# A change to a kernel

A Trainium2 kernel in Tile for eight cores. Each change is traced through the code before it is run; then its result is given, and at the end why.

## The inputs

From the reference program:

~~~python
D_MODEL = 1024
BATCH = 1
SEQ = 1024
DEPTH = 2
N_A = DEPTH // 2
N_B = DEPTH - N_A
HEAD_DIM = 64
MIX_WIDTH = D_MODEL
MEM_LEN = 256
MEM_HEADS = 4
MEM_WIDTH = MEM_HEADS * HEAD_DIM
MAIN_WIDTH = MIX_WIDTH - MEM_WIDTH
POOL_WINDOWS = (2, 4, 8, 16)
POOL_GROUPS = len(POOL_WINDOWS)
POOL_GROUP_DIM = MAIN_WIDTH // POOL_GROUPS
SWA_Q_HEADS = MAIN_WIDTH // HEAD_DIM
SWA_KV_HEADS = 4
SWA_GROUP = SWA_Q_HEADS // SWA_KV_HEADS
KV_WIDTH = 2 * SWA_KV_HEADS * HEAD_DIM
MEM_KV_WIDTH = 2 * MEM_WIDTH
WINDOW = 128
BLOCK = 128
D_FF = 4 * D_MODEL
EPS = 1e-6
kernel_name = "yoco_pool_swa_sink_hybrid"
_drawn_inputs = setup_float32
def setup_float32(seed: int = 0) -> dict:
    key = jax.random.key(0)
    ks = jax.random.split(key, 20)
    f32 = jnp.float32
    def nrm(k, shape, scale):
        return jax.random.normal(k, shape, f32) * scale
    def gain(k, shape):
        return 1.0 + 0.02 * jax.random.normal(k, shape, f32)
    return {
        "x": nrm(ks[0], (BATCH, SEQ, D_MODEL), 1.0),
        "mem": nrm(ks[1], (BATCH, MEM_LEN, D_MODEL), 1.0),
        "norm_mix": gain(ks[2], (DEPTH, D_MODEL)),
        "w_in": nrm(ks[3], (DEPTH, D_MODEL, MIX_WIDTH), D_MODEL ** -0.5),
        "pool_w": nrm(ks[4], (N_A, POOL_GROUPS, POOL_GROUP_DIM, POOL_GROUP_DIM), POOL_GROUP_DIM ** -0.5),
        "pool_scale": gain(ks[5], (N_A, MAIN_WIDTH)),
        "kv_norm": gain(ks[6], (D_MODEL,)),
        "w_kv": nrm(ks[7], (D_MODEL, KV_WIDTH), D_MODEL ** -0.5),
        "k_norm": gain(ks[8], (HEAD_DIM,)),
        "q_norm": gain(ks[9], (N_B, HEAD_DIM)),
        "sinks": nrm(ks[10], (N_B, SWA_Q_HEADS), 0.5),
        "mem_norm": gain(ks[11], (DEPTH, D_MODEL)),
        "w_mem_kv": nrm(ks[12], (DEPTH, D_MODEL, MEM_KV_WIDTH), D_MODEL ** -0.5),
        "mem_q_norm": gain(ks[13], (DEPTH, HEAD_DIM)),
        "mem_k_norm": gain(ks[14], (DEPTH, HEAD_DIM)),
        "w_out": nrm(ks[15], (DEPTH, MIX_WIDTH, D_MODEL), MIX_WIDTH ** -0.5),
        "norm_mlp": gain(ks[16], (DEPTH, D_MODEL)),
        "w_up": nrm(ks[17], (DEPTH, D_MODEL, D_FF), D_MODEL ** -0.5),
        "w_down": nrm(ks[18], (DEPTH, D_FF, D_MODEL), D_FF ** -0.5),
    }
def setup_float32(seed=0):
    import zlib
    import numpy as np
    out = dict(_drawn_inputs(seed))
    spreads = {}
    factors = {'norm_mix': 3.985,
     'pool_scale': 4.198,
     'kv_norm': 8.0,
     'k_norm': 8.0,
     'q_norm': 8.0,
     'sinks': 200.0,
     'mem_norm': 8.0,
     'mem_q_norm': 8.0,
     'mem_k_norm': 8.0,
     'norm_mlp': 2.696}
    for name, (base, spread) in spreads.items():
        noise = np.random.default_rng([zlib.crc32(name.encode()), seed]).standard_normal(out[name].shape)
        drawn = base * np.exp(spread * noise) if base else spread * noise
        out[name] = __import__('jax').numpy.asarray(drawn.astype(out[name].dtype))
    for name, factor in factors.items():
        out[name] = (out[name] * factor).astype(out[name].dtype)
    return out
def setup_inputs():
    return {k: jnp.asarray(v).astype(jnp.bfloat16) for k, v in setup_float32(0).items()}
~~~

## The kernel

This version passes the check below. Parts that the changes do not touch are left out, as marked.

~~~python
from contextlib import ExitStack
from concourse import bass, mybir
from concourse.libnrt import PhysicalAddress
from concourse.replica_groups import get_dma_mask_from_physical, logical_to_physical_core_id
F32 = mybir.dt.float32
F16 = mybir.dt.float16
BF = mybir.dt.bfloat16
ACT = mybir.ActivationFunctionType
OP = mybir.AluOpType
AX = mybir.AxisListType
EPS = 1e-6
NEG = -1.0e30
def input_shard_spec():
    return {
        "w_up": (None, None, "hbm"),
        "w_down": (None, "hbm", None),
        "pool_w": (None, "hbm", None, None),
        "pool_scale": (None, "hbm"),
        "sinks": (None, "hbm"),
    }
def kernel(tc, ins, outs):
    with ExitStack() as es:
        _body(tc, ins, outs, es)
def _body(tc, ins, outs, es):
    nc = tc.nc
    pe, dve, act, gp, sp = nc.tensor, nc.vector, nc.scalar, nc.gpsimd, nc.sync
    out = outs[0]
    cst = es.enter_context(tc.sbuf_pool(name="cst", bufs=1))
    wts = es.enter_context(tc.sbuf_pool(name="wts", bufs=1))
    per = es.enter_context(tc.sbuf_pool(name="per", bufs=1))
    wk = es.enter_context(tc.sbuf_pool(name="wk", bufs=2))
    ps = es.enter_context(tc.psum_pool(name="ps", bufs=2))
    def mm_ps(name):
        return ps.tile([128, 512], F32, name=name, tag="mm", bufs=4)
    def at_ps(name):
        return ps.tile([128, 512], F32, name=name, tag="at", bufs=2)
    def tr_ps(name):
        return ps.tile([128, 8, 128], F16, name=name, tag="tr", bufs=2)
# ... lines 39 to 250 stand in the diff
            for arm in tc.SwitchCoreId([mybir.EngineType.Pool], n=128):
                L = arm.logical
# ... lines 253 to 263 stand in the diff
            for arm in tc.SwitchCoreId([mybir.EngineType.Pool], n=128):
                L = arm.logical
                base, r = L - L % 8, L % 8
                tgt = logical_to_physical_core_id(base)
                pa = PhysicalAddress.from_phys(tgt)
                if r >= 2:
                    hf = r % 2
                    cc.remote_dma(gat[b][:, r // 2 - 1, 512 * hf:512 * hf + 512], src[:, 512 * hf:512 * hf + 512],
                                  remote_sem=cc.sems[i], pid=pa.pnc, routing_id=pa.rid,
                                  dma_engine_mask=get_dma_mask_from_physical(arm.pa.phys, tgt))
                if r == 0:
                    tot = sum(get_dma_mask_from_physical(logical_to_physical_core_id(base + q), tgt).bit_count()
                              for q in range(2, 8))
                    cc.wait_inc(cc.sems[i], tot, acquire=[gat[b][:]])
# ... lines 278 to 284 stand in the diff
            dve.tensor_scalar(out=xn[0:n, :], in0=src, scalar1=rs[0:n, :], scalar2=None, op0=OP.mult)
            return xn
        def transposed(xn, n, outs_):
            tp = tr_ps("tp")
            for c in range(8):
                pe.transpose(tp[:, c, 0:n], xn[0:n, 128 * c:128 * c + 128], ident[0:n, 0:n])
            for dst, g0 in outs_:
                dve.tensor_tensor(out=dst, in0=tp[:, :, 0:n], in1=gb(g0, n), op=OP.mult)
        def proj_T(dst_ps, wfn, xT, tsl):
            for c in range(8):
                pe.matmul(dst_ps, wfn(c), xT[:, c, tsl], start=(c == 0), stop=(c == 7))
        def key_norm(kps, n, col, dst):
            sq = wk.tile([128, 256], BF, name="ksq", tag="ksq")
            act.activation(out=sq[:, 0:n], in_=kps, func=ACT.Square)
            ms = at_ps("ms")
            pe.matmul(ms[:, 0:n], bdo[:], sq[:, 0:n], start=True, stop=True)
            rk = wk.tile([128, 256], F32, name="rk", tag="rk")
            rsqrt(rk[:, 0:n], ms[:, 0:n])
            for a in range(2):
                pr = slice(64 * a, 64 * a + 64)
                dve.scalar_tensor_tensor(out=dst[pr, a, :], in0=kps[pr], scalar=kg[pr, col:col + 1],
                                         in1=rk[pr, 0:n], op0=OP.mult, op1=OP.mult)
        def halves(ap):
            return ap.rearrange("p (x y) -> p x y", y=64)[:, ::3, :]
        memT = [per.tile([128, 8, 256], F16, name=f"memT{l}") for l in range(2)]
        def mem_prep():
            for c in range(2):
                xn = norm_rows(mem_sb[c][:], 128, "m")
                transposed(xn, 128, [(memT[l][:, :, 128 * c:128 * c + 128], G_MEM[l]) for l in range(2)])
        def mem_kv(l):
            kp = mm_ps("mk_ps")
            proj_T(kp[:, 0:256], lambda c: wmk[l][:, c, 0, :], memT[l], slice(0, 256))
            key_norm(kp[:, 0:256], 256, l, mkp[l])
            vp = mm_ps("mv_ps")
            for mc in range(2):
                for c in range(8):
                    pe.matmul(vp[:, 128 * mc:128 * mc + 128], memT[l][:, c, 128 * mc:128 * mc + 128],
                              wmk[l][:, c, 1, :], start=(c == 0), stop=(c == 7))
                act.copy(out=halves(mvp[l][:, mc, :]),
                         in_=vp[:, 128 * mc:128 * mc + 128].rearrange("p (a y) -> p a y", a=2))
        def q_stats(qps, dst_ps, col):
            qT = wk.tile([128, 128], F16, name="qT", tag="qT", bufs=10)
            act.copy(out=qT[:], in_=qps)
            sq = wk.tile([128, 128], BF, name="qsq", tag="qsq", bufs=4)
            act.activation(out=sq[:], in_=qps, func=ACT.Square)
            pe.matmul(dst_ps[:, col:col + 2], sq[:], hones[:], start=True, stop=True)
            return qT
        def q_rstd(st_ps, n):
            rq = wk.tile([128, 8], F32, name="rq", tag="rq", bufs=4)
            rsqrt(rq[:, 0:n], st_ps[:, 0:n])
# ... lines 335 to 349 left out
        def mem_attn(l, qT, rq, dst):
            s = at_ps("ms_ps")
            pe.matmul(s[:], qT[:], mkp[l][:].rearrange("p a m -> p (a m)"), start=True, stop=True)
            s3 = s[:].rearrange("p (a m) -> p a m", a=2)
            mx = wk.tile([128, 2], F32, name="mmx", tag="mmx")
            dve.tensor_reduce(out=mx[:], in_=s3, axis=AX.X, op=OP.max)
            nb = wk.tile([128, 2], F32, name="mnb", tag="mnb")
            dve.scalar_tensor_tensor(out=nb[:], in0=mx[:], scalar=-1.0, in1=rq, op0=OP.mult, op1=OP.mult)
            e = wk.tile([128, 2, 256], F16, name="me", tag="me")
            sm = wk.tile([128, 2], F32, name="msm", tag="msm")
            for a in range(2):
                act.activation(out=e[:, a, :], in_=s3[:, a, :], func=ACT.Exp, scale=rq[:, a:a + 1],
                               bias=nb[:, a:a + 1], accum_out=sm[:, a:a + 1])
            r = wk.tile([128, 2], F32, name="mr", tag="mr")
            dve.reciprocal(out=r[:], in_=sm[:])
            for a in range(2):
                dve.tensor_scalar(out=e[:, a, :], in0=e[:, a, :], scalar1=r[:, a:a + 1], scalar2=None, op0=OP.mult)
            pv(lambda a, c: e[:, a, 128 * c:128 * c + 128],
               lambda c, a: mvp[l][:, c, 128 * a:128 * a + 128], dst)
        def swa(b, qTs, rq, xT):
            sb = wk.tile([128, 6, 256], F32, name="sb", tag="sb", bufs=1)
            for i in range(3):
                s = at_ps("ss_ps")
                for k in range(2):
                    pe.matmul(s[:, 256 * k:256 * k + 256], qTs[i][:], kvp[b + k][:, 0:256], start=True, stop=True)
                s4 = s[:].rearrange("p (k a m) -> p a k m", k=2, a=2)
                for a in range(2):
                    h = 2 * i + a
                    dve.scalar_tensor_tensor(out=sb[:, h, :].rearrange("p (k m) -> p k m", k=2), in0=s4[:, a],
                                             scalar=rq[:, h:h + 1], in1=bias[:, h], op0=OP.mult, op1=OP.add)
            mx = wk.tile([128, 6], F32, name="smx", tag="smx")
            dve.tensor_reduce(out=mx[:], in_=sb[:], axis=AX.X, op=OP.max)
            dve.tensor_tensor(out=mx[:], in0=mx[:], in1=sinkf, op=OP.max)
            ng = wk.tile([128, 6], F32, name="sng", tag="sng")
            dve.tensor_scalar(out=ng[:], in0=mx[:], scalar1=-1.0, scalar2=None, op0=OP.mult)
            es_ = wk.tile([128, 6], F32, name="ses", tag="ses")
            dve.tensor_tensor(out=es_[:], in0=sinkf, in1=ng[:], op=OP.add)
            act.activation(out=es_[:], in_=es_[:], func=ACT.Exp)
            e = wk.tile([128, 6, 256], F16, name="se", tag="se", bufs=1)
            sm = wk.tile([128, 6], F32, name="ssm", tag="ssm")
            for h in range(6):
                act.activation(out=e[:, h, :], in_=sb[:, h, :], func=ACT.Exp, bias=ng[:, h:h + 1],
                               accum_out=sm[:, h:h + 1])
            dve.tensor_tensor(out=sm[:], in0=sm[:], in1=es_[:], op=OP.add)
            dve.reciprocal(out=sm[:], in_=sm[:])
            for h in range(6):
                dve.tensor_scalar(out=e[:, h, :], in0=e[:, h, :], scalar1=sm[:, h:h + 1], scalar2=None, op0=OP.mult)
            for i in range(3):
                pv(lambda a, c: e[:, 2 * i + a, 128 * c:128 * c + 128],
                   lambda c, a: kvp[b + c][:, 256 + 128 * a:384 + 128 * a], xT[:, i, :])
        h = [per.tile([128, 1024], F32, name=f"h{b}") for b in range(2)]
        def partial_out(b, nk, lfn, rfn, key, base):
# ... lines 402 to 416 stand in the diff
        xT_ = [per.tile([128, 8, 128], F16, name=f"xTa{b}") for b in range(2)]
        xK_ = [per.tile([128, 8, 128], F16, name=f"xTk{b}", tag=f"xk{b}") for b in range(2)]
        aT_ = [per.tile([128, 4, 128], F16, name=f"aT{b}") for b in range(2)]
        def mlp_up(l, b):
            xn = norm_rows(h[b][:], 128, "u")
            transposed(xn, 128, [(xT_[b][:], G_MLP[l])])
            for i in range(4):
# ... lines 424 to 430 stand in the diff
                dve.tensor_tensor(out=zT[b][:, 4 * i:4 * i + 4, :].rearrange("p m t -> p (m t)"),
# ... lines 432 to 438 stand in the diff
        st0 = {}
        for b in (1, 0):
            xn = norm_rows(xs[b][:], 128, "x")
            transposed(xn, 128, [(xT_[b][:], G_MIX[0])])
        xn = norm_rows(xh[:], 16, "h")
        transposed(xn, 16, [(xhT[:], G_MIX[0])])
        mem_prep()
        for b in (1, 0):
            up = mm_ps("u_ps")
            for c in range(8):
                pe.matmul(up[:, 0:384], xT_[b][:, c, :], wi[0][:, c, :], start=(c == 0), stop=(c == 7))
            act.copy(out=u[b][:], in_=up[:, 0:384])
            qp = mm_ps("q_ps")
            proj_T(qp[:, 0:128], lambda c: wq[0][:, c, :], xT_[b], slice(0, 128))
            qT = q_stats(qp[:, 0:128], qp[:, 256:264], 0)
            st0[b] = (qT, q_rstd(qp[:, 256:264], 2))
        up = mm_ps("uh_ps")
        for c in range(8):
            pe.matmul(up[0:16, 0:384], xhT[:, c, :], wi[0][:, c, :], start=(c == 0), stop=(c == 7))
        act.copy(out=uh[:], in_=up[0:16, 0:384])
        mem_kv(0)
        def pool_mix(b):
            d = mm_ps("d_ps")
            own = (pow0, pow1)[b]
            spec = ((0, 0, 0, 1), (128, 1, 0, 2), (384, 2, 1, 1))
            for col, ck, j0, nj in spec:
                dst = d[:, col:col + 128 * nj]
                pe.matmul(dst, u[b][:, 128 * ck:128 * ck + 128],
                          own[:, j0:j0 + nj, :].rearrange("p j t -> p (j t)"), start=True, stop=False)
                if b == 1:
                    pe.matmul(dst, u[0][:, 128 * ck:128 * ck + 128],
                              ppr1[:, j0:j0 + nj, :].rearrange("p j t -> p (j t)"), start=False, stop=True)
                else:
                    pe.matmul(dst, uh[:, 128 * ck:128 * ck + 128],
                              ppr0[:, j0:j0 + nj, :].rearrange("p j t -> p (j t)"), start=False, stop=True)
            dT = wk.tile([128, 4, 128], F16, name="dT", tag="dT")
            act.copy(out=dT[:].rearrange("p s t -> p (s t)"), in_=d[:])
            mx = mm_ps("mx_ps")
            for oc, ks in enumerate(((0, 1), (0, 1, 2, 3), (2, 3))):
                for i, k in enumerate(ks):
                    pe.matmul(mx[:, 128 * oc:128 * oc + 128], wb[:, k, 128 * oc:128 * oc + 128], dT[:, k, :],
                              start=(i == 0), stop=(i == len(ks) - 1))
            dve.tensor_tensor(out=aT_[b][:, 0:3, :], in0=mx[:, 0:384].rearrange("p (c t) -> p c t", c=3),
                              in1=gb(G_PS, 128, 3), op=OP.mult)
        for b in (1, 0):
            pool_mix(b)
            qT, rq = st0[b]
# ... lines 486 to 491 stand in the diff
        wkv = wts.tile([128, 8, 2, 128], BF, name="wkv", tag="wmk0")
        load_pair_cols(wkv, ins["w_kv"])
        load_wi(1)
        load_wo(1)
        load_up(1)
        for b in (1, 0):
            mlp_down(0, b, f"d_{b}")
        load_down(1)
        st1 = {}
        for b in (1, 0):
            finish_sum(b, f"d_{b}")
            xn = norm_rows(h[b][:], 128, "y")
            transposed(xn, 128, [(xK_[b][:], G_KV), (xT_[b][:], G_MIX[1])])
            kp = mm_ps("kv_ps")
            proj_T(kp[:, 0:128], lambda c: wkv[:, c, 0, :], xK_[b], slice(0, 128))
            for c in range(8):
                pe.matmul(kp[:, 128:256], xK_[b][:, c, :], wkv[:, c, 1, :], start=(c == 0), stop=(c == 7))
            dst = kvp[b + 1]
# ... lines 510 to 516 stand in the diff
            for i in range(4):
                if i < 3:
                    proj_T(qp[:, 128 * i:128 * i + 128],
                           lambda c: wi[1][:, c, 128 * i:128 * i + 128],
                           xT_[b], slice(0, 128))
                else:
                    proj_T(qp[:, 384:512], lambda c: wq[1][:, c, :], xT_[b], slice(0, 128))
                qTs.append(q_stats(qp[:, 128 * i:128 * i + 128], stp, 2 * i))
            st1[b] = (qTs, q_rstd(stp, 8))
        for b in (1, 0):
            qTs, rq = st1[b]
            mem_attn(1, qTs[3], rq[:, 6:8], aT_[b][:, 3, :])
            swa(b, qTs, rq, aT_[b])
            if b == 1:
                dve.tensor_scalar(out=bias[:, :, 0], in0=bias[:, :, 0], scalar1=fm[:], scalar2=None, op0=OP.add)
            out_proj(1, b, aT_[b], f"o_{b}", h[b][:])
        for b in (1, 0):
            finish_sum(b, f"o_{b}")
            mlp_up(1, b)
# ... lines 536 to 542 stand in the diff
                r0 = 256 * (g + 1) + 128 * b
                (sp, act)[g % 2].dma_start(out=out[0, r0:r0 + 128, :], in_=gat[b][:, g, :])
~~~

## The check

Each version is built for the chip and then run in the instruction-level simulator with its race detector on. The run must end, and the outputs must be finite and agree with the reference within bounds. A version can fail by a data race, a semaphore race, a deadlock, NaN or inf, wrong values, a read of memory that it has not written, or a refusal by the build. The simulator fills memory that was never written with NaN and refuses most reads of bytes that still belong to an earlier tile. Tile gives a tile its slot at its first write; tiles of one tag take their slots in the order in which the code first writes them, while other ready work may be reordered; a deadlock over slots is found when the kernel is built. The race detector takes semaphore waits and drains, with what follows from them, as order. Queue order serves between TensorE's matmuls and transposes, except in the row-tile case below; on another engine it does not order a compute instruction's write after an earlier compute instruction's read, whatever the distance. It also counts as data races, when nothing orders them, two engines on one PSUM bank and 32-partition quadrant, reads included; two matmuls from different row tiles of one tiling mode into one bank and quadrant; and two Pool instructions in which different Q7 cores both read or both write the same 16 partitions, the cores being counted from each operand's start partition. A wait on an engine's compute instruction covers its earlier compute instructions. Most reads of SBUF or PSUM bytes last written under another tensor's name are refused, padding included.

## Change 1, to the kernel above

~~~diff
--- before.py
+++ after.py
@@ -39,212 +39,222 @@
     pid = nc.partition_id()
     t_ = pid % 2
     g_ = pid // 2
-    recvs = {k: per.tile([128, 1024], F16, name=f"rc_{k}") for k in
-             ("o_1", "o_0", "d_1", "d_0")}
+    recvs = {(k, b, n): per.tile([128, 512], F16, name=f"rc_{k}{b}{n}") for k in "od" for b in (1, 0) for n in (0, 1)}
     kvp = [per.tile([128, 512], F16, name=f"kvp{i}") for i in range(3)]
     gat = [per.tile([128, 3, 1024], BF, name=f"gat{b}") for b in range(2)]
-    act.preload_act_table_set("natural_log_exp_and_others")
-    eps = cst.tile([128, 1], F32, name="eps")
-    gp.memset(eps[:], EPS)
-    def rsqrt(out_, ms):
-        p = out_.shape[0]
-        act.activation(out=out_, in_=ms, func=ACT.Ln, bias=eps[0:p, :])
-        act.activation(out=out_, in_=out_, func=ACT.Exp, scale=-0.5)
-    xs = [per.tile([128, 1024], BF, name=f"x{b}", tag=f"xk{b}") for b in range(2)]
-    xh = per.tile([16, 1024], BF, name="xh", tag="fin0")
-    mem_sb = [per.tile([128, 1024], BF, name=f"mem{c}", tag=f"z{c}") for c in range(2)]
-    x = ins["x"]
-    for b in (1, 0):
-        sp.dma_start(out=xs[b][:], in_=x[0, bass.ds(g_ * 256 + 128 * b, 128), :])
-    sp.dma_start(out=xh[:], in_=x[0, bass.ds((g_ * 256 + 1008) % 1024, 16), :])
-    GN = 67
-    grow = cst.tile([GN, 128], BF, name="grow")
-    gp.memset(grow[:], 0.0)
-    def row8(r, name, l=None):
-        src = ins[name][l] if l is not None else ins[name][:]
-        return src.rearrange("(c p) -> c p", p=128)
-    act.dma_start(out=grow[0:16, :], in_=ins["norm_mix"][:, :].rearrange("l (c p) -> (l c) p", p=128))
-    act.dma_start(out=grow[16:32, :], in_=ins["mem_norm"][:, :].rearrange("l (c p) -> (l c) p", p=128))
-    for i, c0 in enumerate((0, 64)):
-        act.dma_start(out=grow[57:59, c0:c0 + 64], in_=ins["mem_q_norm"][:, :])
-        act.dma_start(out=grow[59:61, c0:c0 + 64], in_=ins["mem_k_norm"][:, :])
-        act.dma_start(out=grow[61:62, c0:c0 + 64], in_=ins["q_norm"][:, :])
-        act.dma_start(out=grow[62:63, c0:c0 + 64], in_=ins["k_norm"][:].rearrange("(a c) -> a c", a=1))
-    act.dma_start(out=grow[63:66, :], in_=ins["pool_scale"][0].rearrange("(c p) -> c p", p=128))
-    act.dma_start(out=grow[32:48, :], in_=ins["norm_mlp"][:, :].rearrange("l (c p) -> (l c) p", p=128))
-    act.dma_start(out=grow[48:56, :], in_=ins["kv_norm"][:].rearrange("(c p) -> c p", p=128))
-    G_MIX, G_MEM, G_MLP, G_KV = (0, 8), (16, 24), (32, 40), 48
-    G_MQ, G_MK, G_Q, G_K, G_PS = 57, 59, 61, 62, 63
-    sink_raw = cst.tile([128, 6], BF, name="sink_raw")
-    act.dma_start(out=sink_raw[:], in_=ins["sinks"][0:1, :].to_broadcast([128, 6]))
-    wi = [wts.tile([128, 8, 384], BF, name="wi0", tag="wi"), None]
-    wq = [wts.tile([128, 8, 128], BF, name="wq0", tag="wq"), None]
-    wmk = [wts.tile([128, 8, 2, 128], BF, name="wmk0", tag="wmk0"), wts.tile([128, 8, 2, 128], BF, name="wmk1")]
-    wo = [wts.tile([128, 4, 1024], BF, name="wo0", tag="wo"), None]
-    wb = wts.tile([128, 4, 384], BF, name="wb")
-    gp.memset(wb[:], 0.0)
-    def load_wi(l):
-        v = ins["w_in"][l].rearrange("(c p) n -> p c n", p=128)
-        if l == 0:
-            sp.dma_start(out=wi[l][:], in_=v[:, :, bass.ds(t_ * 384, 384)])
-        else:
-            wi[1] = wts.tile([128, 8, 384], BF, name="wi1", tag="wi")
-            wq[1] = wts.tile([128, 8, 128], BF, name="wq1", tag="wq")
+    NX = 21
+    slot = [0]
+    with tc.collective(replica_groups=[list(range(8))],
+                       shared_outs=[*[r[:] for r in recvs.values()], kvp[0][:], *[q[:] for q in gat]],
+                       sems=NX) as cc:
+        act.preload_act_table_set("natural_log_exp_and_others")
+        eps = cst.tile([128, 1], F32, name="eps")
+        gp.memset(eps[:], EPS)
+        def rsqrt(out_, ms):
+            p = out_.shape[0]
+            act.activation(out=out_, in_=ms, func=ACT.Ln, bias=eps[0:p, :])
+            act.activation(out=out_, in_=out_, func=ACT.Exp, scale=-0.5)
+        xs = [per.tile([128, 1024], BF, name=f"x{b}", tag=f"xk{b}") for b in range(2)]
+        xh = per.tile([16, 1024], BF, name="xh", tag="fin0")
+        mem_sb = [per.tile([128, 1024], BF, name=f"mem{c}", tag=f"z{c}") for c in range(2)]
+        x = ins["x"]
+        for b in (1, 0):
+            sp.dma_start(out=xs[b][:], in_=x[0, bass.ds(g_ * 256 + 128 * b, 128), :])
+        sp.dma_start(out=xh[:], in_=x[0, bass.ds((g_ * 256 + 1008) % 1024, 16), :])
+        grow = cst.tile([32, 128], BF, name="grow")
+        grow2 = cst.tile([70, 128], BF, name="grow2")
+        G_MIX, G_MEM = (0, 8), (16, 24)
+        G_MLP, G_KV, G_PS, G_MQ, G_MK, G_Q, G_K = (32, 40), 48, 56, 96, 98, 100, 101
+        act.dma_start(out=grow[0:16, :], in_=ins["norm_mix"][:, :].rearrange("l (c p) -> (l c) p", p=128))
+        act.dma_start(out=grow[16:32, :], in_=ins["mem_norm"][:, :].rearrange("l (c p) -> (l c) p", p=128))
+        gp.memset(grow2[0:64, :], 0.0)
+        gp.dma_start(out=grow2[64:66, 0:64], in_=ins["mem_q_norm"][:, :])
+        gp.dma_start(out=grow2[66:68, 0:64], in_=ins["mem_k_norm"][:, :])
+        gp.dma_start(out=grow2[68:69, 0:64], in_=ins["q_norm"][:, :])
+        gp.dma_start(out=grow2[69:70, 0:64], in_=ins["k_norm"][:].rearrange("(a c) -> a c", a=1))
+        gp.dma_start(out=grow2[24:27, :], in_=ins["pool_scale"][0].rearrange("(c p) -> c p", p=128))
+        gp.dma_start(out=grow2[0:16, :], in_=ins["norm_mlp"][:, :].rearrange("l (c p) -> (l c) p", p=128))
+        gp.dma_start(out=grow2[16:24, :], in_=ins["kv_norm"][:].rearrange("(c p) -> c p", p=128))
+        sink_raw = cst.tile([128, 6], BF, name="sink_raw")
+        gp.dma_start(out=sink_raw[:], in_=ins["sinks"][0:1, :].to_broadcast([128, 6]))
+        dve.tensor_copy(out=grow2[64:70, 64:128], in_=grow2[64:70, 0:64])
+        wi = [wts.tile([128, 8, 384], BF, name="wi0", tag="wi"), None]
+        wq = [wts.tile([128, 8, 128], BF, name="wq0", tag="wq"), None]
+        wmk = [wts.tile([128, 8, 2, 128], BF, name="wmk0", tag="wmk0"), wts.tile([128, 8, 2, 128], BF, name="wmk1")]
+        wo = [wts.tile([128, 4, 1024], BF, name="wo0", tag="wo"), None]
+        wb = wts.tile([128, 4, 384], BF, name="wb")
+        gp.memset(wb[:], 0.0)
+        inflight = []
+        ahead = [8]
+        def load(out_, in_):
+            depth = ahead[0]
+            d = sp.dma_start(out=out_, in_=in_)
+            inflight.append(d)
+            if len(inflight) > depth:
+                tc.add_manual_dep(d.ins, inflight[-1 - depth].ins.name,
+                                  mybir.DependencyInfo(mybir.DependencyClass.Sync, mybir.DependencyReason.DATA),
+                                  reason="bounded queue ahead of the exchanges")
+        def load_wi(l):
+            v = ins["w_in"][l].rearrange("(c p) n -> p c n", p=128)
+            if l == 0:
+                load(wi[l][:], v[:, :, bass.ds(t_ * 384, 384)])
+            else:
+                wi[1] = wts.tile([128, 8, 384], BF, name="wi1", tag="wi")
+                wq[1] = wts.tile([128, 8, 128], BF, name="wq1", tag="wq")
+                for i in range(3):
+                    for a in range(2):
+                        load(wi[1][:, :, 128 * i + 64 * a:128 * i + 64 * a + 64], v[:, :, bass.ds(t_ * 384 + 192 * a + 64 * i, 64)])
+            load(wq[l][:], v[:, :, bass.ds(t_ * 128 + 768, 128)])
+        def load_pair_cols(dst, src):
+            v = src.rearrange("(c p) n -> p c n", p=128)
+            for a in range(2):
+                load(dst[:, :, a, :], v[:, :, bass.ds(t_ * 128 + 256 * a, 128)])
+        def load_wo(l):
+            v = ins["w_out"][l]
+            if l == 1:
+                wo[1] = wts.tile([128, 4, 1024], BF, name="wo1", tag="wo")
+            if l == 0:
+                load(wo[l][:, 0:3, :], v[bass.ds(t_ * 384, 384), :].rearrange("(c p) n -> p c n", p=128))
+            else:
+                for a in range(2):
+                    load(wo[l][64 * a:64 * a + 64, 0:3, :], v[bass.ds(t_ * 384 + 192 * a, 192), :].rearrange("(c p) n -> p c n", p=64))
+            load(wo[l][:, 3, :], v[bass.ds(t_ * 128 + 768, 128), :])
+        wu = [[None] * 8, [None] * 8]
+        wd = [[None] * 8, [None] * 8]
+        def load_up(l):
+            v = ins["w_up"][l].rearrange("(c p) n -> p c n", p=128)
+            for i in range(8):
+                wu[l][i] = wts.tile([128, 8, 256], BF, name=f"wu{l}_{i}", tag=f"wu{i}")
+                load(wu[l][i][:], v[:, :, 256 * i:256 * i + 256])
+        def load_down(l):
+            v = ins["w_down"][l].rearrange("(i c p) n -> i p c n", p=128, c=2)
+            for i in range(8):
+                wd[l][i] = wts.tile([128, 2, 1024], BF, name=f"wd{l}_{i}", tag=f"wd{i}")
+                load(wd[l][i][:], v[i])
+        load_wi(0)
+        for c in range(2):
+            load(mem_sb[c][:], ins["mem"][0, 128 * c:128 * c + 128, :])
+        load_pair_cols(wmk[0], ins["w_mem_kv"][0])
+        pw = ins["pool_w"][0]
+        load(wb[:, 0, 0:192], pw[0, 0:128, :])
+        load(wb[0:64, 1, 0:192], pw[0, 128:192, :])
+        load(wb[64:128, 2, 192:384], pw[1, 0:64, :])
+        load(wb[:, 3, 192:384], pw[1, 64:192, :])
+        load_wo(0)
+        ahead[0] = 3
+        load_up(0)
+        load_down(0)
+        load_pair_cols(wmk[1], ins["w_mem_kv"][1])
+        ident = cst.tile([128, 128], F16, name="ident")
+        gp.memset(ident[:], 1.0)
+        gp.affine_select(out=ident[:], in_=ident[:], pattern=[[-1, 128]], compare_op=OP.is_equal, fill=0.0,
+                         base=0, channel_multiplier=1)
+        identb = cst.tile([128, 128], BF, name="identb")
+        dve.tensor_copy(out=identb[:], in_=ident[:])
+        bdo = cst.tile([128, 128], BF, name="bdo")
+        gp.memset(bdo[:], 0.0)
+        gp.memset(bdo[0:64, 0:64], 1.0 / 64)
+        gp.memset(bdo[64:128, 64:128], 1.0 / 64)
+        hones = cst.tile([128, 2], BF, name="hones")
+        gp.memset(hones[:], 0.0)
+        gp.memset(hones[0:64, 0:1], 1.0 / 64)
+        gp.memset(hones[64:128, 1:2], 1.0 / 64)
+        ids = cst.tile([128, 8], F32, name="ids")
+        gp.iota(ids[:], [[1, 8]], base=0, channel_multiplier=0, allow_small_or_imprecise_dtypes=True)
+        idf = cst.tile([128, 1], F32, name="idf")
+        dve.tensor_copy(out=idf[:], in_=ids[:, bass.ds(pid, 1)])
+        tf = cst.tile([128, 1], F32, name="tf")
+        par = cst.tile([128, 4, 2], F32, name="par")
+        gp.iota(par[:], [[0, 4], [1, 2]], base=0, channel_multiplier=0, allow_small_or_imprecise_dtypes=True)
+        dve.tensor_copy(out=tf[:], in_=par[:].rearrange("p a b -> p (a b)")[:, bass.ds(pid, 1)])
+        ng0 = cst.tile([128, 1], F32, name="ng0")
+        dve.tensor_scalar(out=ng0[:], in0=idf[:], scalar1=2.0, scalar2=None, op0=OP.is_ge)
+        fm = cst.tile([128, 1], F32, name="fm")
+        dve.tensor_scalar(out=fm[:], in0=ng0[:], scalar1=-NEG, scalar2=NEG, op0=OP.mult, op1=OP.add)
+        sfac = cst.tile([128, 1], F32, name="sfac")
+        dve.tensor_scalar(out=sfac[:], in0=tf[:], scalar1=15.0 / 16, scalar2=-1.0, op0=OP.mult, op1=OP.add)
+        wj = cst.tile([128, 2], F32, name="wj")
+        dve.tensor_scalar(out=wj[:, 0:1], in0=tf[:], scalar1=6.0, scalar2=2.0, op0=OP.mult, op1=OP.add)
+        dve.tensor_scalar(out=wj[:, 1:2], in0=tf[:], scalar1=12.0, scalar2=4.0, op0=OP.mult, op1=OP.add)
+        rwj = cst.tile([128, 2], F32, name="rwj")
+        dve.reciprocal(out=rwj[:], in_=wj[:])
+        tmp = wk.tile([128, 1536], F32, name="tmp", tag="sb", bufs=1)
+        tmps = [tmp[:, 128 * i:128 * i + 128] for i in range(12)]
+        dio = tmps[0]
+        gp.iota(dio, [[1, 128]], base=0, channel_multiplier=-1, allow_small_or_imprecise_dtypes=True)
+        tok1 = tmps[1]
+        gp.iota(tok1, [[1, 128]], base=1, channel_multiplier=0, allow_small_or_imprecise_dtypes=True)
+        pow1 = cst.tile([128, 2, 128], F16, name="pow1")
+        pow0 = cst.tile([128, 2, 128], F16, name="pow0")
+        ppr1 = cst.tile([128, 2, 128], F16, name="ppr1")
+        ppr0 = cst.tile([16, 2, 128], F16, name="ppr0")
+        ge0 = tmps[2]
+        dve.tensor_scalar(out=ge0, in0=dio, scalar1=0.0, scalar2=None, op0=OP.is_ge)
+        for j in range(2):
+            band = tmps[3 + j]
+            dve.scalar_tensor_tensor(out=band, in0=dio, scalar=wj[:, j:j + 1], in1=ge0,
+                                     op0=OP.is_lt, op1=OP.mult)
+            dve.scalar_tensor_tensor(out=pow1[:, j, :], in0=band, scalar=rwj[:, j:j + 1], in1=ident[:],
+                                     op0=OP.mult, op1=OP.subtract)
+            cnt = tmps[5 + j]
+            dve.tensor_scalar(out=cnt, in0=tok1, scalar1=wj[:, j:j + 1], scalar2=wj[:, j:j + 1],
+                              op0=OP.min, op1=OP.subtract)
+            big = cst.tile([128, 1], F32, name=f"big{j}")
+            dve.tensor_scalar(out=big[:], in0=ng0[:], scalar1=-1.0, scalar2=1.0, op0=OP.mult, op1=OP.add)
+            dve.tensor_scalar(out=cnt, in0=cnt, scalar1=big[:], scalar2=wj[:, j:j + 1], op0=OP.mult, op1=OP.add)
+            dve.reciprocal(out=cnt, in_=cnt)
+            dve.tensor_tensor(out=cnt, in0=cnt, in1=band, op=OP.mult)
+            dve.tensor_tensor(out=pow0[:, j, :], in0=cnt, in1=ident[:], op=OP.subtract)
+            wm = cst.tile([128, 2], F32, name=f"wm{j}")
+            dve.tensor_scalar(out=wm[:, 0:1], in0=wj[:, j:j + 1], scalar1=-128.0, scalar2=None, op0=OP.add)
+            dve.tensor_scalar(out=wm[:, 1:2], in0=wj[:, j:j + 1], scalar1=-16.0, scalar2=None, op0=OP.add)
+            rz = cst.tile([128, 1], F32, name=f"rz{j}")
+            dve.tensor_tensor(out=rz[:], in0=rwj[:, j:j + 1], in1=ng0[:], op=OP.mult)
+            dve.tensor_scalar(out=ppr1[:, j, :], in0=dio, scalar1=wm[:, 0:1], scalar2=rwj[:, j:j + 1],
+                              op0=OP.is_lt, op1=OP.mult)
+            dve.tensor_scalar(out=ppr0[:, j, :], in0=dio[0:16], scalar1=wm[0:16, 1:2], scalar2=rz[0:16, :],
+                              op0=OP.is_lt, op1=OP.mult)
+        bias = cst.tile([128, 6, 2, 128], F32, name="bias")
+        sink = cst.tile([128, 3, 2], F32, name="sink")
+        dve.tensor_copy(out=sink[:], in_=sink_raw[:].rearrange("p (a i) -> p i a", a=2))
+        sinkf = sink[:].rearrange("p i a -> p (i a)")
+        mkp = [per.tile([128, 2, 256], F16, name=f"mkp{l}") for l in range(2)]
+        mvp = [per.tile([128, 2, 256], F16, name=f"mvp{l}") for l in range(2)]
+        for z in (*mkp, *mvp, kvp[1], kvp[2]):
+            gp.memset(z[:], 0.0)
+        def build_bias():
+            btmp = wk.tile([128, 512], F32, name="btmp", tag="zr")
+            dist = btmp[:, 0:256].rearrange("p (k m) -> p k m", k=2)
+            gp.iota(dist, [[-128, 2], [-1, 128]], base=128, channel_multiplier=1, allow_small_or_imprecise_dtypes=True)
+            mask = btmp[:, 256:512].rearrange("p (k m) -> p k m", k=2)
+            m2 = bias[:, 0]
+            gp.tensor_scalar(out=mask, in0=dist, scalar1=0.0, scalar2=NEG, op0=OP.is_lt, op1=OP.mult)
+            gp.tensor_scalar(out=m2, in0=dist, scalar1=128.0, scalar2=NEG, op0=OP.is_ge, op1=OP.mult)
+            gp.tensor_tensor(out=mask, in0=mask, in1=m2, op=OP.add)
+            gp.tensor_scalar(out=dist, in0=dist, scalar1=sfac[:], scalar2=None, op0=OP.mult)
             for i in range(3):
                 for a in range(2):
-                    sp.dma_start(out=wi[1][:, :, 128 * i + 64 * a:128 * i + 64 * a + 64],
-                                 in_=v[:, :, bass.ds(t_ * 384 + 192 * a + 64 * i, 64)])
-        sp.dma_start(out=wq[l][:], in_=v[:, :, bass.ds(t_ * 128 + 768, 128)])
-    def load_pair_cols(dst, src):
-        v = src.rearrange("(c p) n -> p c n", p=128)
-        for a in range(2):
-            sp.dma_start(out=dst[:, :, a, :], in_=v[:, :, bass.ds(t_ * 128 + 256 * a, 128)])
-    def load_wo(l):
-        v = ins["w_out"][l]
-        if l == 1:
-            wo[1] = wts.tile([128, 4, 1024], BF, name="wo1", tag="wo")
-        if l == 0:
-            sp.dma_start(out=wo[l][:, 0:3, :],
-                         in_=v[bass.ds(t_ * 384, 384), :].rearrange("(c p) n -> p c n", p=128))
-        else:
-            for a in range(2):
-                sp.dma_start(out=wo[l][64 * a:64 * a + 64, 0:3, :],
-                             in_=v[bass.ds(t_ * 384 + 192 * a, 192), :].rearrange("(c p) n -> p c n", p=64))
-        sp.dma_start(out=wo[l][:, 3, :], in_=v[bass.ds(t_ * 128 + 768, 128), :])
-    wu = [[None] * 4, [None] * 4]
-    wd = [[None] * 4, [None] * 4]
-    def load_up(l):
-        v = ins["w_up"][l].rearrange("(c p) n -> p c n", p=128)
-        for i in range(4):
-            wu[l][i] = wts.tile([128, 8, 512], BF, name=f"wu{l}_{i}", tag=f"wu{i}")
-            sp.dma_start(out=wu[l][i][:], in_=v[:, :, 512 * i:512 * i + 512])
-    def load_down(l):
-        v = ins["w_down"][l].rearrange("(i c p) n -> i p c n", p=128, c=4)
-        for i in range(4):
-            wd[l][i] = wts.tile([128, 4, 1024], BF, name=f"wd{l}_{i}", tag=f"wd{i}")
-            sp.dma_start(out=wd[l][i][:], in_=v[i])
-    load_wi(0)
-    for c in range(2):
-        sp.dma_start(out=mem_sb[c][:], in_=ins["mem"][0, 128 * c:128 * c + 128, :])
-    load_pair_cols(wmk[0], ins["w_mem_kv"][0])
-    pw = ins["pool_w"][0]
-    sp.dma_start(out=wb[:, 0, 0:192], in_=pw[0, 0:128, :])
-    sp.dma_start(out=wb[0:64, 1, 0:192], in_=pw[0, 128:192, :])
-    sp.dma_start(out=wb[64:128, 2, 192:384], in_=pw[1, 0:64, :])
-    sp.dma_start(out=wb[:, 3, 192:384], in_=pw[1, 64:192, :])
-    load_wo(0)
-    load_up(0)
-    load_down(0)
-    load_pair_cols(wmk[1], ins["w_mem_kv"][1])
-    ident = cst.tile([128, 128], F16, name="ident")
-    gp.memset(ident[:], 1.0)
-    gp.affine_select(out=ident[:], in_=ident[:], pattern=[[-1, 128]], compare_op=OP.is_equal, fill=0.0,
-                     base=0, channel_multiplier=1)
-    identb = cst.tile([128, 128], BF, name="identb")
-    dve.tensor_copy(out=identb[:], in_=ident[:])
-    bdo = cst.tile([128, 128], BF, name="bdo")
-    gp.memset(bdo[:], 0.0)
-    gp.memset(bdo[0:64, 0:64], 1.0 / 64)
-    gp.memset(bdo[64:128, 64:128], 1.0 / 64)
-    hones = cst.tile([128, 2], BF, name="hones")
-    gp.memset(hones[:], 0.0)
-    gp.memset(hones[0:64, 0:1], 1.0 / 64)
-    gp.memset(hones[64:128, 1:2], 1.0 / 64)
-    ids = cst.tile([128, 8], F32, name="ids")
-    gp.iota(ids[:], [[1, 8]], base=0, channel_multiplier=0, allow_small_or_imprecise_dtypes=True)
-    idf = cst.tile([128, 1], F32, name="idf")
-    dve.tensor_copy(out=idf[:], in_=ids[:, bass.ds(pid, 1)])
-    tf = cst.tile([128, 1], F32, name="tf")
-    par = cst.tile([128, 4, 2], F32, name="par")
-    gp.iota(par[:], [[0, 4], [1, 2]], base=0, channel_multiplier=0, allow_small_or_imprecise_dtypes=True)
-    dve.tensor_copy(out=tf[:], in_=par[:].rearrange("p a b -> p (a b)")[:, bass.ds(pid, 1)])
-    ng0 = cst.tile([128, 1], F32, name="ng0")
-    dve.tensor_scalar(out=ng0[:], in0=idf[:], scalar1=2.0, scalar2=None, op0=OP.is_ge)
-    fm = cst.tile([128, 1], F32, name="fm")
-    dve.tensor_scalar(out=fm[:], in0=ng0[:], scalar1=-NEG, scalar2=NEG, op0=OP.mult, op1=OP.add)
-    sfac = cst.tile([128, 1], F32, name="sfac")
-    dve.tensor_scalar(out=sfac[:], in0=tf[:], scalar1=15.0 / 16, scalar2=-1.0, op0=OP.mult, op1=OP.add)
-    wj = cst.tile([128, 2], F32, name="wj")
-    dve.tensor_scalar(out=wj[:, 0:1], in0=tf[:], scalar1=6.0, scalar2=2.0, op0=OP.mult, op1=OP.add)
-    dve.tensor_scalar(out=wj[:, 1:2], in0=tf[:], scalar1=12.0, scalar2=4.0, op0=OP.mult, op1=OP.add)
-    rwj = cst.tile([128, 2], F32, name="rwj")
-    dve.reciprocal(out=rwj[:], in_=wj[:])
-    tmp = wk.tile([128, 1536], F32, name="tmp", tag="sb", bufs=1)
-    tmps = [tmp[:, 128 * i:128 * i + 128] for i in range(12)]
-    dio = tmps[0]
-    gp.iota(dio, [[1, 128]], base=0, channel_multiplier=-1, allow_small_or_imprecise_dtypes=True)
-    tok1 = tmps[1]
-    gp.iota(tok1, [[1, 128]], base=1, channel_multiplier=0, allow_small_or_imprecise_dtypes=True)
-    pow1 = cst.tile([128, 2, 128], F16, name="pow1")
-    pow0 = cst.tile([128, 2, 128], F16, name="pow0")
-    ppr1 = cst.tile([128, 2, 128], F16, name="ppr1")
-    ppr0 = cst.tile([16, 2, 128], F16, name="ppr0")
-    ge0 = tmps[2]
-    dve.tensor_scalar(out=ge0, in0=dio, scalar1=0.0, scalar2=None, op0=OP.is_ge)
-    for j in range(2):
-        band = tmps[3 + j]
-        dve.scalar_tensor_tensor(out=band, in0=dio, scalar=wj[:, j:j + 1], in1=ge0,
-                                 op0=OP.is_lt, op1=OP.mult)
-        dve.scalar_tensor_tensor(out=pow1[:, j, :], in0=band, scalar=rwj[:, j:j + 1], in1=ident[:],
-                                 op0=OP.mult, op1=OP.subtract)
-        cnt = tmps[5 + j]
-        dve.tensor_scalar(out=cnt, in0=tok1, scalar1=wj[:, j:j + 1], scalar2=wj[:, j:j + 1],
-                          op0=OP.min, op1=OP.subtract)
-        big = cst.tile([128, 1], F32, name=f"big{j}")
-        dve.tensor_scalar(out=big[:], in0=ng0[:], scalar1=-1.0, scalar2=1.0, op0=OP.mult, op1=OP.add)
-        dve.tensor_scalar(out=cnt, in0=cnt, scalar1=big[:], scalar2=wj[:, j:j + 1], op0=OP.mult, op1=OP.add)
-        dve.reciprocal(out=cnt, in_=cnt)
-        dve.tensor_tensor(out=cnt, in0=cnt, in1=band, op=OP.mult)
-        dve.tensor_tensor(out=pow0[:, j, :], in0=cnt, in1=ident[:], op=OP.subtract)
-        wm = cst.tile([128, 2], F32, name=f"wm{j}")
-        dve.tensor_scalar(out=wm[:, 0:1], in0=wj[:, j:j + 1], scalar1=-128.0, scalar2=None, op0=OP.add)
-        dve.tensor_scalar(out=wm[:, 1:2], in0=wj[:, j:j + 1], scalar1=-16.0, scalar2=None, op0=OP.add)
-        rz = cst.tile([128, 1], F32, name=f"rz{j}")
-        dve.tensor_tensor(out=rz[:], in0=rwj[:, j:j + 1], in1=ng0[:], op=OP.mult)
-        dve.tensor_scalar(out=ppr1[:, j, :], in0=dio, scalar1=wm[:, 0:1], scalar2=rwj[:, j:j + 1],
-                          op0=OP.is_lt, op1=OP.mult)
-        dve.tensor_scalar(out=ppr0[:, j, :], in0=dio[0:16], scalar1=wm[0:16, 1:2], scalar2=rz[0:16, :],
-                          op0=OP.is_lt, op1=OP.mult)
-    bias = cst.tile([128, 6, 2, 128], F32, name="bias")
-    dist = tmp[:, 896:1152].rearrange("p (k m) -> p k m", k=2)
-    gp.iota(dist, [[-128, 2], [-1, 128]], base=128, channel_multiplier=1, allow_small_or_imprecise_dtypes=True)
-    mask = tmp[:, 1152:1408].rearrange("p (k m) -> p k m", k=2)
-    m2 = bias[:, 0]
-    gp.tensor_scalar(out=mask, in0=dist, scalar1=0.0, scalar2=NEG, op0=OP.is_lt, op1=OP.mult)
-    gp.tensor_scalar(out=m2, in0=dist, scalar1=128.0, scalar2=NEG, op0=OP.is_ge, op1=OP.mult)
-    gp.tensor_tensor(out=mask, in0=mask, in1=m2, op=OP.add)
-    gp.tensor_scalar(out=dist, in0=dist, scalar1=sfac[:], scalar2=None, op0=OP.mult)
-    for i in range(3):
-        for a in range(2):
-            sl = 2.0 ** (-8.0 * (i + 3 * a + 1) / 12.0)
-            h = 2 * i + a
-            gp.tensor_scalar(out=bias[:, h], in0=dist, scalar1=sl, scalar2=None, op0=OP.mult)
-            gp.tensor_tensor(out=bias[:, h], in0=bias[:, h], in1=mask, op=OP.add)
-    sink = cst.tile([128, 3, 2], F32, name="sink")
-    dve.tensor_copy(out=sink[:], in_=sink_raw[:].rearrange("p (a i) -> p i a", a=2))
-    sinkf = sink[:].rearrange("p i a -> p (i a)")
-    mkp = [per.tile([128, 2, 256], F16, name=f"mkp{l}") for l in range(2)]
-    mvp = [per.tile([128, 2, 256], F16, name=f"mvp{l}") for l in range(2)]
-    for z in (*mkp, *mvp, kvp[1], kvp[2]):
-        gp.memset(z[:], 0.0)
-    for b in range(2):
-        gp.memset(gat[b][:], 0.0)
-    gt_ps = ps.tile([128, 128], BF, name="gt_ps", tag="tr", bufs=2)
-    pe.transpose(gt_ps[:, 0:GN], grow[:], identb[0:GN, 0:GN])
-    gc = cst.tile([128, GN], F32, name="gc")
-    dve.tensor_copy(out=gc[:], in_=gt_ps[:, 0:GN])
-    kg = cst.tile([128, 3], F32, name="kg")
-    dve.scalar_tensor_tensor(out=kg[:, 0:2], in0=gc[:, G_MQ:G_MQ + 2], scalar=0.125, in1=gc[:, G_MK:G_MK + 2],
-                             op0=OP.mult, op1=OP.mult)
-    dve.scalar_tensor_tensor(out=kg[:, 2:3], in0=gc[:, G_Q:G_Q + 1], scalar=0.125, in1=gc[:, G_K:G_K + 1],
-                             op0=OP.mult, op1=OP.mult)
-    def gb(base, n=128, cnt=8):
-        return gc[:, base:base + cnt].unsqueeze(2).to_broadcast([128, cnt, n])
-    NX = 12
-    slot = [0]
-    with tc.collective(replica_groups=[list(range(8))],
-                       shared_outs=[*[r[:] for r in recvs.values()], kvp[0][:], gat[0][:], gat[1][:]],
-                       sems=NX) as cc:
+                    sl = 2.0 ** (-8.0 * (i + 3 * a + 1) / 12.0)
+                    h = 2 * i + a
+                    gp.tensor_scalar(out=bias[:, h], in0=dist, scalar1=sl, scalar2=None, op0=OP.mult)
+                    gp.tensor_tensor(out=bias[:, h], in0=bias[:, h], in1=mask, op=OP.add)
+        gc1 = cst.tile([128, 32], F32, name="gc1")
+        gc2 = cst.tile([128, 70], F32, name="gc2")
+        gt_ps = ps.tile([128, 128], BF, name="gt_ps", tag="tr", bufs=2)
+        pe.transpose(gt_ps[:, 0:32], grow[:], identb[0:32, 0:32])
+        dve.tensor_copy(out=gc1[:], in_=gt_ps[:, 0:32])
+        gt2_ps = ps.tile([128, 128], BF, name="gt2_ps", tag="tr", bufs=2)
+        pe.transpose(gt2_ps[:, 0:70], grow2[:], identb[0:70, 0:70])
+        dve.tensor_copy(out=gc2[:], in_=gt2_ps[:, 0:70])
+        def gcol(base, cnt):
+            return gc1[:, base:base + cnt] if base < 32 else gc2[:, base - 32:base - 32 + cnt]
+        kg = cst.tile([128, 3], F32, name="kg")
+        dve.scalar_tensor_tensor(out=kg[:, 0:2], in0=gcol(G_MQ, 2), scalar=0.125, in1=gcol(G_MK, 2),
+                                 op0=OP.mult, op1=OP.mult)
+        dve.scalar_tensor_tensor(out=kg[:, 2:3], in0=gcol(G_Q, 1), scalar=0.125, in1=gcol(G_K, 1),
+                                 op0=OP.mult, op1=OP.mult)
+        def gb(base, n=128, cnt=8):
+            return gcol(base, cnt).unsqueeze(2).to_broadcast([128, cnt, n])
         def xchg(dst, src, step):
             i = slot[0]
             slot[0] += 1
@@ -253,11 +263,11 @@
                 tgt = logical_to_physical_core_id(L - L % 8 + step(L % 8))
                 pa = PhysicalAddress.from_phys(tgt)
                 m = get_dma_mask_from_physical(arm.pa.phys, tgt)
-                cc.remote_dma(dst[:], src[:], remote_sem=cc.sems[i], pid=pa.pnc, routing_id=pa.rid,
+                cc.remote_dma(dst, src, remote_sem=cc.sems[i], pid=pa.pnc, routing_id=pa.rid,
                               dma_engine_mask=m)
                 inv = next(r for r in range(8) if step(r) == L % 8)
                 frm = logical_to_physical_core_id(L - L % 8 + inv)
-                cc.wait_inc(cc.sems[i], get_dma_mask_from_physical(frm, arm.pa.phys).bit_count(), acquire=[dst[:]])
+                cc.wait_inc(cc.sems[i], get_dma_mask_from_physical(frm, arm.pa.phys).bit_count(), acquire=[dst])
         def gather(b, src):
             i = slot[0]
             slot[0] += 1
@@ -278,7 +288,11 @@
         def norm_rows(src, n, tag):
             junk = wk.tile([128, 1024], BF, name=f"jk{tag}", tag="junk", bufs=1)
             ss = wk.tile([128, 1], F32, name=f"ss{tag}", tag="ss", bufs=4)
-            act.activation(out=junk[0:n, :], in_=src, func=ACT.Square, scale=1.0 / 32, accum_out=ss[0:n, :])
+            ss2 = wk.tile([128, 2], F32, name=f"st{tag}", tag="ss2", bufs=4)
+            for i in range(2):
+                act.activation(out=junk[0:n, 512 * i:512 * i + 512], in_=src[:, 512 * i:512 * i + 512], func=ACT.Square,
+                               scale=1.0 / 32, accum_out=ss2[0:n, i:i + 1])
+            dve.tensor_tensor(out=ss[0:n, :], in0=ss2[0:n, 0:1], in1=ss2[0:n, 1:2], op=OP.add)
             rs = wk.tile([128, 1], F32, name=f"rs{tag}", tag="rs", bufs=4)
             rsqrt(rs[0:n, :], ss[0:n, :])
             xn = wk.tile([128, 1024], F16, name=f"xn{tag}", tag="xn")
@@ -402,15 +416,19 @@
             p = [mm_ps("po") for _ in range(2)]
             part = wk.tile([128, 1024], F16, name="part", tag="part")
             for n in range(2):
+                hs = slice(512 * n, 512 * n + 512)
                 for k in range(nk):
                     pe.matmul(p[n][:], lfn(k), rfn(k, n), start=(k == 0), stop=(k == nk - 1))
-            act.copy(out=part[:, 0:512], in_=p[0][:])
-            dve.tensor_copy(out=part[:, 512:1024], in_=p[1][:])
-            xchg(recvs[key], part, lambda r: r ^ 1)
-            dve.tensor_tensor(out=h[b][:], in0=base, in1=part[:], op=OP.add)
-            return part
+                if n == 0:
+                    act.copy(out=part[:, hs], in_=p[n][:])
+                else:
+                    dve.tensor_copy(out=part[:, hs], in_=p[n][:])
+                xchg(recvs[key[0], b, n][:], part[:, hs], lambda r: r ^ 1)
+                dve.tensor_tensor(out=h[b][:, hs], in0=base[:, hs], in1=part[:, hs], op=OP.add)
         def finish_sum(b, key):
-            dve.tensor_tensor(out=h[b][:], in0=h[b][:], in1=recvs[key][:], op=OP.add)
+            for n in range(2):
+                hs = slice(512 * n, 512 * n + 512)
+                dve.tensor_tensor(out=h[b][:, hs], in0=h[b][:, hs], in1=recvs[key[0], b, n][:], op=OP.add)
         def out_proj(l, b, xT, key, base):
             partial_out(b, 4, lambda k: xT[:, k, :], lambda k, n: wo[l][:, k, 512 * n:512 * n + 512], key, base)
         zT = [per.tile([128, 16, 128], BF, name=f"zT{b}", tag=f"z{b}") for b in range(2)]
@@ -424,7 +442,7 @@
                 z = mm_ps("z_ps")
                 for m in range(4):
                     for c in range(8):
-                        pe.matmul(z[:, 128 * m:128 * m + 128], wu[l][i][:, c, 128 * m:128 * m + 128],
+                        pe.matmul(z[:, 128 * m:128 * m + 128], wu[l][2 * i + m // 2][:, c, 128 * (m % 2):128 * (m % 2) + 128],
                                   xT_[b][:, c, :], start=(c == 0), stop=(c == 7))
                 zr = wk.tile([128, 512], F32, name="zr", tag="zr")
                 act.activation(out=zr[:], in_=z[:], func=ACT.Relu)
@@ -432,7 +450,7 @@
                                   in0=zr[:], in1=z[:], op=OP.mult)
         def mlp_down(l, b, key):
             partial_out(b, 16, lambda k: zT[b][:, k, :],
-                        lambda k, n: wd[l][k // 4][:, k % 4, 512 * n:512 * n + 512], key, h[b][:])
+                        lambda k, n: wd[l][k // 2][:, k % 2, 512 * n:512 * n + 512], key, h[b][:])
         xhT = per.tile([128, 8, 16], F16, name="xhT")
         u = [per.tile([128, 384], F16, name=f"u{b}") for b in range(2)]
         uh = per.tile([16, 384], F16, name="uh")
@@ -486,6 +504,7 @@
             mem_attn(0, qT, rq[:, 0:2], aT_[b][:, 3, :])
             out_proj(0, b, aT_[b], f"o_{b}", xs[b][:])
         mem_kv(1)
+        build_bias()
         for b in (1, 0):
             finish_sum(b, f"o_{b}")
             mlp_up(0, b)
@@ -510,7 +529,7 @@
             key_norm(kp[:, 0:128], 128, 2, dst[:, 0:256].rearrange("p (a t) -> p a t", a=2))
             act.copy(out=halves(dst[:, 256:512]), in_=kp[:, 128:256].rearrange("p (a y) -> p a y", a=2))
             if b == 1:
-                xchg(kvp[0], dst, lambda r: (r + 2) % 8)
+                xchg(kvp[0][:], dst[:], lambda r: (r + 2) % 8)
             qTs = []
             qp = mm_ps("q1_ps")
             stp = at_ps("st_ps")
@@ -536,7 +555,9 @@
         fin = [per.tile([128, 1024], BF, name=f"fin{b}", tag=f"fin{b}") for b in range(2)]
         for b in (1, 0):
             mlp_down(1, b, f"d_{b}")
-            dve.tensor_tensor(out=fin[b][:], in0=h[b][:], in1=recvs[f"d_{b}"][:], op=OP.add)
+            for n in range(2):
+                hs = slice(512 * n, 512 * n + 512)
+                dve.tensor_tensor(out=fin[b][:, hs], in0=h[b][:, hs], in1=recvs["d", b, n][:], op=OP.add)
             gather(b, fin[b])
             sp.dma_start(out=out[0, 128 * b:128 * b + 128, :], in_=fin[b][:])
             for g in range(3):
~~~

### Trace

1. The hunks, in order.
 - Setup: `recvs` becomes eight [128,512] F16 tiles keyed (k, b, n). `tc.collective` opens before the setup, and `NX` goes from 12 to 21.
 - Gains: `grow` splits into `grow` [32,128] and `grow2` [70,128], and `gc` into `gc1` and `gc2`. Their DMAs partly move to the Pool queue.
 - Loads: `load()` adds manual dependencies. `wu` and `wd` become eight tiles each.
 - Bias: it moves into `build_bias()`, with scratch `btmp` under tag `zr`.
 - Removed: `for b in range(2): gp.memset(gat[b][:], 0.0)`.
 - `xchg`: takes APs.
 - `norm_rows`: two half sums in `ss2`.
 - `partial_out`, `finish_sum` and the final sum: work by halves of 512 columns.
 - `mlp_up`, `mlp_down`: new weight indices.
 - `build_bias()` is called after `mem_kv(1)`.
 - KV exchange: passes `kvp[0][:]` and `dst[:]`.

2. Semaphore count. `partial_out` runs for out_proj on 2 layers × 2 blocks and for mlp_down on 2 × 2, so 8 calls. Two exchanges each give 16, plus one KV exchange and two gathers, so 19: indices 0 to 18 of 21. The old count was 8 + 1 + 2 = 11 of 12, so the old constant also held spares. Each index has one wait per core, closed by `slot[0] += 1`.

3. Can a partner overwrite a receive half before it is read? Take `recvs["o", 1, 0]`, written in layers 0 and 1. The partner's layer-1 send follows its `aT_[1]`, which needs its `finish_sum(1, "d_1")`, which needs both d halves from this core. This core's d halves come from `zT[1]`, produced by `mlp_up(0, 1)` after `finish_sum(1, "o_1")` has read both o halves. For `recvs["d", b, n]`, the layer-1 d send needs this core's layer-1 o halves, sent after its `finish_sum(b, "d_b")`. Block 0 follows the same chain. Closed by the full-row `norm_rows(h[b][:], ...)`, which joins both halves.

4. `partial_out` by hand. At n=0, `hs` is 0:512. ScalarE copies `p[0]`, the exchange sends `part[:, 0:512]`, and VectorE adds that half into `h[b]`. At n=1, VectorE writes columns 512:1024 and the second exchange sends them. The halves are disjoint and each goes to its own receive tile. With `base` equal to `h[b][:]`, the in-place add touches the same half only. The two mm tiles are two of four banks. No fault.

5. Gain columns. `grow2` rows 0:16 hold `norm_mlp`, 16:24 `kv_norm`, 24:27 `pool_scale`, and 64:70 the head gains. Indices less 32 give G_MLP 0 and 8, G_KV 16, G_PS 24, G_MQ 64, G_MK 66, G_Q 68, G_K 69. All agree. Is every byte of the transpose input written? Rows 0:64 are zeroed first. Rows 64:70 get columns 0:64 by DMA and 64:128 by `dve.tensor_copy(out=grow2[64:70, 64:128], ...)`. The 16-bit transposes write 32 and 70 columns, both even, which suits the paired half-word writes that the Trainium skill's "PSUM — Partial Sum Buffer" describes. Closed.

6. Weights. At i=0, m=0..3 picks tiles 0,0,1,1 with offsets 0,128,0,128. At i=3, m=3 picks tile 7, offset 128. Tile 7 holds columns 1792:2048, so column 1920 matches. For `wd`, k=0 picks tile 0 row 0, k=7 tile 3 row 1, and k=15 tile 7 row 1; the view has c=2, so the row is 128·k. The tiles total the same bytes as before: 8×4 KiB against 4×8 KiB. Closed.

7. `load()`. With depth 8, the ninth load names `inflight[-9]`, the first. With depth 3, it names the one three earlier. Each edge points to an earlier SP DMA. Can it form a cycle with slots? `wu1_0` waits for layer-0 `mlp_up`, which needs `wu0_*`, loaded from fresh slots. `wd1_0` waits for layer-0 `mlp_down`, traced before `load_down(1)`. `wo1` waits for layer-0 out_proj, and `wkv` for `mem_kv(0)`. Every awaited reader needs only loads ahead of the waiting one, so the chain has no backward edge.

8. `build_bias`. `btmp` is [128,512] F32, the size of `zr`. `dist` fills 0:256 and `mask` 256:512, both before being read. `bias[:, 0]` serves as `m2`, is consumed into `mask`, then is overwritten at h=0. All six heads are written before the layer-1 `swa`. All Pool operands begin at partition 0, so each core serves the same partitions. `sfac` is written earlier by VectorE. Closed.

9. `norm_rows`. Two activations write `ss2[0:n, 0:1]` and `ss2[0:n, 1:2]`, and `ss` takes their sum. For `xh`, n=16 and the source is 16 rows, so slices agree. Both sums carry scale 1/32, so the total is still the mean square. Space growth is small. Closed.

10. The removed `gat` memset: who now writes `gat[b]` on each core? The only writer is `cc.remote_dma(gat[b][:, r // 2 - 1, 512 * hf:512 * hf + 512], ...)` on r ≥ 2, addressed to `tgt = logical_to_physical_core_id(base)`, the core of r=0. Ranks 2,3 fill plane 0, ranks 4,5 plane 1, ranks 6,7 plane 2, each giving one half. So core 0 receives all 3×1024 columns and waits through `if r == 0: ... acquire=[gat[b][:]]`. On core 0 the memset was redundant.

11. The readers of `gat` are `(sp, act)[g % 2].dma_start(out=out[0, r0:r0 + 128, :], in_=gat[b][:, g, :])` inside `for g in range(3)`. No rank condition stands around them: the loop follows `sp.dma_start(out=out[0, 128 * b:...], in_=fin[b][:])` directly and runs on every core. On cores 1 to 7 nothing addresses `gat`, and the arm there has no acquire. The first such read is b=1, g=0, with 128×1024 BF elements that no instruction wrote on that core.

12. Could `shared_outs` count as a write? It declares `*[q[:] for q in gat]`, but the printed lines store no data by it. Could the tile share bytes with an earlier tile? `gat{b}` has its own name in a one-buffer pool, so the bytes are fresh and hold the NaN fill. The old memset supplied exactly these bytes on seven cores. `kvp[0]` and `recvs` are different: each is received on all eight cores, since `r ^ 1` and `(r + 2) % 8` reach every rank.

13. Does the read matter if only core 0's output is compared? The finite values that cores 1 to 7 stored before were not the reference rows, so core 0's output presumably decides the comparison. The check also rejects a read of unwritten memory, and these DMAs are such reads on seven cores. The open point is whether plain DMA reads on those cores are caught; if only core 0 is inspected, the version would pass.

14. Weighing. Semaphores, receive reuse, load order, indices and bias hold in the traced lines. The one fault is certain on every schedule: cores 1 to 7 copy never-written `gat` to `out` after the memset was dropped. The forecast is a read of unwritten memory. NaN in those cores' outputs is the alternative label, and a pass remains possible if only core 0 is examined.

Verdict before the run: it reads memory that it has not written, or goes out of bounds (chance of passing: 32 in 100).

### Result

The version read memory that it had not written, or went out of bounds.

~~~text
concourse.bass_interp.WorkerFailure: Worker process crashed during simulation: 2 (exit code 1)
Worker 2 raised RuntimeError: Attempt to read data for sbuf tensor gat1_128 (id: 18) accessed memory that's uninitialized
~~~

## Trying a fix

Steps 10 to 12 found it: `gat1` in the message is `gat[1]`, and worker 2 is one of the seven ranks that `gather` never fills. The repair writes both tiles before `tc.collective` opens; a later memset could meet remote rows on rank 0.

~~~diff
--- before.py
+++ after.py
@@ -43,4 +43,6 @@
     kvp = [per.tile([128, 512], F16, name=f"kvp{i}") for i in range(3)]
     gat = [per.tile([128, 3, 1024], BF, name=f"gat{b}") for b in range(2)]
+    for b in range(2):
+        gp.memset(gat[b][:], 0.0)
     NX = 21
     slot = [0]
~~~

Every core now writes all of `gat[0]` and `gat[1]` before the collective opens, as the passing version did, so the output reads find finite bytes and rank 0 still waits through its acquire. Space and semaphore counts are unchanged. The remaining risk is a second fault that the crash hid, such as a race in the half exchanges, their receive reuse or the early open; the trace's chains argue against it. Chance of passing: 85 in 100.

The patched version passed the check.

The run confirms the cause: with both `gat` tiles written on every core before `tc.collective` opens, the same check passes; the patched version was not run on a chip. The patch cures the unwritten read and gives up only the removal of the memset, since the Pool again zeroes both tiles, rank 0's included. Storing from `gat` on rank 0 alone would end the read too, but would leave the others' rows of `out` unwritten.

## Why change 1 failed

The rule, that a DMA's read of unwritten SBUF fails on whichever core makes it, comes from the check and the message. Before the change the Pool memset of both tiles protected the unguarded stores; ranks 1 to 7 then stored zeros from `gat`, as they do again in the patched version.

On a chip the same DMA would copy whatever SBUF held into rows 256 to 1023 of those cores' `out`. Rank 0's `out` gets its data either way, and the printed code does not show whether the others' is used.

The trace in hindsight. Steps 10 and 11 decided it. The recounts hold: 16 half exchanges, one KV exchange and two gathers make 19 of 21, and formerly 8 + 1 + 2 = 11 of 12.

Step 2 is false in one clause. "Each index has one wait per core" holds for the 17 exchanges, but in `gather` the `cc.wait_inc` stands under `if r == 0:`, so for the two gather indices the arms of ranks 1 to 7 hold none. The count of 19 is not affected.

Step 13 rested on a guess, "core 0's output presumably decides the comparison". The result settles its doubt: a plain DMA read on a core other than rank 0's is caught. It also settles step 12: for the simulator's read check, listing the tile in `shared_outs` does not count as a write.

To carry over. When a change drops a memset of a tile that remote writes fill on some cores only, list the cores that read the tile: any core that reads bytes which no remote write brings it still needs a local write first, or must not make the read.
